# A change to a kernel

A Trainium2 kernel in Tile. Each change is traced through the code before it is run; then its result is given, and at the end why.

## The inputs

From the reference program:

~~~python
D_MODEL = 1024
BATCH = 1
SEQ = 256
DEPTH = 2
N_HEADS = 16
HEAD_DIM = D_MODEL // N_HEADS
ROPE_DIM = HEAD_DIM // 4
ROPE_THETA = 500000.0
ATTN_SCALE = HEAD_DIM ** -0.5
DILATED_PAIRS = ((128, 1), (512, 4), (2048, 16))
N_DIL = len(DILATED_PAIRS)
BAND_BLOCK = 128
MOBA_BLOCK = 256
MOBA_TOPK = 3
MOBA_QCHUNK = 128
D_FF = 2816
CONV_WIDTH = 3
RMS_EPS = 1e-6
N_LAYERS_A = (DEPTH + 1) // 2
N_LAYERS_B = DEPTH // 2
kernel_name = "hybrid_dilated_moba_convffn"
_drawn_inputs = setup_inputs
def setup_inputs(seed: int = 0) -> dict:
    key = jax.random.key(seed)
    ks = jax.random.split(key, 16)
    hd_all = N_HEADS * HEAD_DIM
    def w(k, shape, fan_in):
        return jax.random.normal(k, shape, jnp.float32) * fan_in ** -0.5
    def gain(k, shape):
        return 1.0 + 0.1 * jax.random.normal(k, shape, jnp.float32)
    return {
        'x': jax.random.normal(ks[0], (BATCH, SEQ, D_MODEL), jnp.float32),
        'attn_norm': gain(ks[1], (DEPTH, D_MODEL)),
        'a_w_qkv': w(ks[2], (N_LAYERS_A, D_MODEL, 3 * N_DIL * hd_all), D_MODEL),
        'a_q_norm': gain(ks[3], (N_LAYERS_A, N_DIL, HEAD_DIM)),
        'a_k_norm': gain(ks[4], (N_LAYERS_A, N_DIL, HEAD_DIM)),
        'a_w_o': w(ks[5], (N_LAYERS_A, hd_all, D_MODEL), hd_all),
        'b_w_qkv': w(ks[6], (N_LAYERS_B, D_MODEL, 3 * hd_all), D_MODEL),
        'b_q_norm': gain(ks[7], (N_LAYERS_B, HEAD_DIM)),
        'b_k_norm': gain(ks[8], (N_LAYERS_B, HEAD_DIM)),
        'b_w_o': w(ks[9], (N_LAYERS_B, hd_all, D_MODEL), hd_all),
        'ffn_norm': gain(ks[10], (DEPTH, D_MODEL)),
        'ffn_w_up': w(ks[11], (DEPTH, D_MODEL, 2 * D_FF), D_MODEL),
        'ffn_conv_w': w(ks[12], (DEPTH, CONV_WIDTH, 2 * D_FF), CONV_WIDTH),
        'ffn_conv_b': 0.01 * jax.random.normal(ks[13], (DEPTH, 2 * D_FF), jnp.float32),
        'ffn_w_down': w(ks[14], (DEPTH, D_FF, D_MODEL), D_FF),
    }
def setup_inputs(seed=0):
    import zlib
    import numpy as np
    out = dict(_drawn_inputs(seed))
    spreads = {}
    factors = {'a_q_norm': 2.836,
     'a_k_norm': 2.823,
     'b_q_norm': 3.488,
     'b_k_norm': 3.897,
     'ffn_conv_b': 5.261}
    for name, (base, spread) in spreads.items():
        noise = np.random.default_rng([zlib.crc32(name.encode()), seed]).standard_normal(out[name].shape)
        drawn = base * np.exp(spread * noise) if base else spread * noise
        out[name] = __import__('jax').numpy.asarray(drawn.astype(out[name].dtype))
    for name, factor in factors.items():
        out[name] = (out[name] * factor).astype(out[name].dtype)
    return out
~~~

## The kernel

This version passes the check below.

~~~python
import math
from contextlib import ExitStack
import numpy as np
import concourse.bass as bass
import concourse.tile as tile
from concourse import mybir
from concourse.masks import make_identity
from concourse._compat import with_exitstack
F32 = mybir.dt.float32
F32R = mybir.dt.float32r
I32 = mybir.dt.int32
AF = mybir.ActivationFunctionType
ALU = mybir.AluOpType
AX = mybir.AxisListType
P = 128
D = 1024
S = 256
NH = 16
HD = 64
NG = 3
DFF = 2816
NFB = DFF // P
PK = 8 + 64 + 128 + 2 * 8 * NFB
EPS = 1e-6
HS = 4
SW = HS * HD
NSEC = NH // HS
NEG = -1.0e30
PAIRS = ((128, 1), (512, 4), (2048, 16))
RAW, WB, QB = 3, 8, 5
def r32(ap):
    return ap.bitcast(F32)
class Stream:
    def __init__(self, nc, pool, srcs):
        self.nc, self.pool, self.srcs = nc, pool, srcs
        self.raw, self.parts = [], []
        self.taken = self.free = 0
    def load(self, n=RAW):
        while len(self.raw) < min(len(self.srcs), len(self.parts) + n):
            src = self.srcs[len(self.raw)]
            t = self.pool.tile(list(src.shape), F32, name="raw", bufs=RAW)
            if len(src.shape) > 3 and src.shape[2] > 1:
                for i in range(src.shape[1]):
                    self.nc.sync.dma_start(t[:, i], src[:, i])
            else:
                self.nc.sync.dma_start(t, src)
            self.raw.append(t)
    def pump(self, n=1):
        for _ in range(n):
            if len(self.parts) < min(len(self.srcs), self.free + WB):
                raw = self.raw[len(self.parts)]
                hi = self.pool.tile(list(raw.shape), F32R, name="whi", bufs=WB)
                lo = self.pool.tile(list(raw.shape), F32R, name="wlo", bufs=WB)
                self.nc.scalar.activation(hi, raw, AF.Copy)
                self.nc.vector.tensor_sub(lo, raw, r32(hi))
                self.parts.append((hi, lo))
                self.load()
    def take(self, n):
        while len(self.parts) < self.taken + n:
            k = len(self.parts)
            self.pump()
            assert len(self.parts) > k
        self.taken += n
        return self.parts[self.taken - n:self.taken]
    def release(self, n):
        self.free += n
@with_exitstack
def trunk_kernel(ctx, tc, x, attn_norm, a_w_qkv, a_w_o, b_w_qkv, b_w_o, ffn_norm, ffn_w_up, ffn_w_down,
                 pack, mask_a, mask_b, out):
    nc = tc.nc
    cp = ctx.enter_context(tc.tile_pool(name="cp", bufs=1))
    wp = ctx.enter_context(tc.tile_pool(name="wp", bufs=1))
    bp = ctx.enter_context(tc.tile_pool(name="bp", bufs=1))
    sp = ctx.enter_context(tc.tile_pool(name="sp", bufs=1))
    ps = ctx.enter_context(tc.tile_pool(name="ps", bufs=1, space=bass.MemoryType.PSUM))
    ctx.enter_context(tc.manual_schedule())
    def qkv_cols(w, k0, nk, c0, n, stride):
        row = w.shape[1]
        return bass.AP(tensor=w.tensor, offset=w.offset + k0 * P * row + c0,
                       ap=[[row, P], [P * row, nk], [stride, n], [1, SW]])
    def qkv_units(w, ng):
        h3 = ng * NH * HD
        for sec in range(NSEC):
            for g in range(ng):
                c0 = g * NH * HD + sec * SW
                yield from (qkv_cols(w, 2 * u, 2, c0, 2, h3) for u in range(4))
            c0 = 2 * h3 + sec * SW
            if ng == 3:
                yield from (qkv_cols(w, 2 * u, 2, c0, 2, NH * HD) for u in range(4))
                c0 += 2 * NH * HD
            yield from (qkv_cols(w, 4 * u, 4, c0, 1, SW) for u in range(2))
    OUT_UNITS = ((0, 0), (0, 1), (1, 0), (1, 1), (0, 2), (1, 2), (0, 3), (1, 3))
    def out_units(w):
        wv = w.rearrange("(k p) n -> p k n", p=P)
        for n, u in OUT_UNITS:
            yield wv[:, 2 * u:2 * u + 2, n * 512:(n + 1) * 512]
    NPAIR = NFB // 2
    NT = 3
    def ffn_units(l):
        wu = ffn_w_up[l].rearrange("(k p) n -> p k n", p=P)
        wd = ffn_w_down[l].rearrange("(b p) n -> p b n", p=P)
        for f in range(NPAIR):
            d = 0 < f <= NPAIR - NT
            for j in range(2):
                c0 = j * DFF + f * 2 * P
                yield from (wu[:, 4 * h:4 * h + 4, c0:c0 + 2 * P] for h in range(2))
                if d:
                    yield wd[:, 2 * (f - 1) + j, :]
        for b in range(NFB - 2 * NT, NFB):
            yield wd[:, b, :]
    ws = Stream(nc, wp, [u for l, (q, ng, o) in enumerate(((a_w_qkv[0], NG, a_w_o[0]), (b_w_qkv[0], 1, b_w_o[0])))
                         for it in (qkv_units(q, ng), out_units(o), ffn_units(l)) for u in it])
    now = [0]
    pre, post = {}, {}
    def at(table, dt, fn, *args):
        table.setdefault(now[0] + dt, []).append((fn, args))
    def turn(fn, pumps=1):
        t = now[0]
        ws.pump(pumps)
        for f, a in pre.pop(t, ()):
            f(*a)
        if fn is not None:
            fn()
        for f, a in post.pop(t, ()):
            f(*a)
        now[0] += 1
    xr = cp.tile([P, 2, D], F32, name="xr")
    def gain_row(eng, src, l):
        g = cp.tile([P, D], F32, name="gain", bufs=1)
        eng.dma_start(g, src[l:l + 1, :].to_broadcast([P, D]))
        return g
    nc.sync.dma_start(xr[:, 0, :], x[0, 0:P, :])
    gain = gain_row(nc.sync, attn_norm, 0)
    ident = cp.tile([P, P], F32, name="ident")
    make_identity(nc, ident)
    ws.load(1)
    nc.sync.dma_start(xr[:, 1, :], x[0, P:S, :])
    ws.load()
    pk = cp.tile([P, PK], F32, name="pk")
    nc.gpsimd.dma_start(pk, pack)
    mA = cp.tile([P, 1152], F32, name="mA")
    nc.gpsimd.dma_start(mA, mask_a)
    mB = cp.tile([P, 384], F32, name="mB")
    nc.gpsimd.dma_start(mB, mask_b)
    gcol = pk[:, 0:8].rearrange("p (j g) -> p j g", j=2)
    tab = pk[:, 8:72].rearrange("p (c j d) -> p c j d", c=2, j=2)
    gbf = pk[:, 72:200].rearrange("p (m d) -> p m d", d=16)
    cwT = [pk[:, 200 + l * 176:376 + l * 176] for l in range(2)]
    CG = cp.tile([P, 2, 4, 2, 16], F32, name="CG")
    SG = cp.tile([P, 2, 4, 2, 16], F32, name="SG")
    for c in range(2):
        o = CG[:, c].rearrange("p g j d -> p (g j) d")
        nc.gpsimd.tensor_mul(o, tab[:, c, 0:1, :].to_broadcast([P, 8, 16]), gbf)
        o = SG[:, c].rearrange("p g j d -> p (g j) d")
        nc.gpsimd.tensor_mul(o[:, :, 0:8], tab[:, c, 1:2, 0:8].to_broadcast([P, 8, 8]), gbf[:, :, 8:16])
        nc.gpsimd.tensor_mul(o[:, :, 8:16], tab[:, c, 1:2, 8:16].to_broadcast([P, 8, 8]), gbf[:, :, 0:8])
    gqk = cp.tile([P, 4], F32, name="gqk")
    nc.gpsimd.tensor_mul(gqk, gcol[:, 0, :], gcol[:, 1, :])
    nc.gpsimd.memset(gqk[0:16, :], 1.0)
    nc.gpsimd.memset(gqk[64:80, :], 1.0)
    MAGIC = 1597463007.0
    def rsqrt_heads(ssq, scale):
        e = nc.gpsimd
        shape = [P, 2 * HS]
        v = sp.tile(shape, F32, name="rs_v", bufs=2)
        e.tensor_scalar(v, ssq, scale, EPS, op0=ALU.mult, op1=ALU.add)
        yi = sp.tile(shape, I32, name="rs_y", bufs=2)
        e.tensor_scalar(yi, v.bitcast(I32), -0.5, MAGIC, op0=ALU.mult, op1=ALU.add)
        y = yi.bitcast(F32)
        for _ in range(3):
            t = sp.tile(shape, F32, name="rs_t", bufs=2)
            e.tensor_mul(t, y, y)
            e.tensor_mul(t, t, v)
            e.tensor_scalar(t, t, -0.5, 1.5, op0=ALU.mult, op1=ALU.add)
            y2 = sp.tile(shape, F32, name="rs_y2", bufs=4)
            e.tensor_mul(y2, t, y)
            y = y2
        return y
    def rsqrt_rows(acc, scale):
        w = sp.tile([P, 4], F32, name="rn_v", bufs=2)
        nc.vector.tensor_scalar(w[:, 0:1], acc[:, 0:1], 64 * scale, 64 * EPS, op0=ALU.mult, op1=ALU.add)
        nc.vector.scalar_tensor_tensor(w[:, 1:2], acc[:, 1:2], 64 * scale, w[:, 0:1], op0=ALU.mult, op1=ALU.add)
        yi = sp.tile([P, 1], I32, name="rn_i", bufs=2)
        nc.vector.tensor_scalar(yi, w[:, 1:2].bitcast(I32), -0.5, MAGIC - 2.0 ** 31, op0=ALU.mult, op1=ALU.add)
        nc.vector.tensor_scalar_mul(w[:, 2:3], w[:, 1:2], 0.25)
        nc.vector.tensor_scalar_mul(w[:, 3:4], w[:, 1:2], 0.0625)
        y = yi.bitcast(F32)
        for i in range(3):
            t = sp.tile([P, 1], F32, name="rn_t", bufs=2)
            nc.vector.scalar_tensor_tensor(t, y, w[:, i + 1:i + 2], y, op0=ALU.mult, op1=ALU.mult)
            y2 = sp.tile([P, 1], F32, name="rn_y", bufs=4)
            nc.vector.scalar_tensor_tensor(y2, t, -3.0, y, op0=ALU.add, op1=ALU.mult)
            y = y2
        return y
    class Norm:
        def __init__(self, dst, c, gain):
            self.dst, self.c, self.gain = dst, c, gain
            self.acc = sp.tile([P, 2], F32, name="nacc", bufs=2)
        def square(self, h):
            junk = sp.tile([P, 512], F32, name="sq", bufs=2)
            nc.scalar.activation(junk, xr[:, self.c, h * 512:(h + 1) * 512], AF.Square,
                                 accum_out=self.acc[:, h:h + 1])
        def scale(self):
            r = rsqrt_rows(self.acc, 1.0 / D)
            self.xn = []
            for h in range(2):
                xn = bp.tile([P, 512], F32, name="qk", bufs=4)
                sl = slice(h * 512, (h + 1) * 512)
                nc.vector.scalar_tensor_tensor(xn, xr[:, self.c, sl], r, self.gain[:, sl], op0=ALU.mult, op1=ALU.mult)
                self.xn.append(xn)
        def transpose(self, h):
            t = ps.tile([P, 512], F32, name="acc", bufs=3)
            for k in range(4):
                nc.tensor.transpose(t[:, k * P:(k + 1) * P], self.xn[h][:, k * P:(k + 1) * P], ident)
            split_T(self.dst, h * 4, 4, self.c, t)
        def finish(self):
            self.scale()
            for h in range(2):
                self.transpose(h)
    def split_T(dst, k0, nk, c, src_ps):
        cs = slice(c * P, (c + 1) * P)
        s = src_ps[:, 0:nk * P].rearrange("p (k t) -> p k t", t=P)
        nc.scalar.activation(dst[:, k0:k0 + nk, 0, cs], s, AF.Copy)
        nc.vector.tensor_sub(dst[:, k0:k0 + nk, 1, cs], s, r32(dst[:, k0:k0 + nk, 0, cs]))
    def new_T():
        return cp.tile([P, 8, 2, S], F32R, name="xT", bufs=2)
    def new_acc():
        return ps.tile([P, 512], F32, name="acc", bufs=3)
    def mm3(acc, T, k, c, hi, lo, first, last):
        cs = slice(c * P, (c + 1) * P)
        nc.tensor.matmul(acc, T[:, k, 0, cs], hi, start=first, stop=False)
        nc.tensor.matmul(acc, T[:, k, 1, cs], hi, start=False, stop=False)
        nc.tensor.matmul(acc, T[:, k, 0, cs], lo, start=False, stop=last)
    def attention(xT, ng, g0, mask, first_hook):
        moff = [0, ng * P]
        aT = new_T()
        def product(n, done):
            nk = 4 // n
            nu = 8 // nk
            box = {}
            def part(c, u):
                def go():
                    if c == 0:
                        box[u] = ws.take(2)
                    if u == 0:
                        box["acc"] = new_acc()
                    for i, (hi, lo) in enumerate(box[u]):
                        for kk in range(nk):
                            k = (u + i) * nk + kk
                            mm3(box["acc"][:, 0:n * SW], xT, k, c, hi[:, kk].rearrange("p j n -> p (j n)"),
                                lo[:, kk].rearrange("p j n -> p (j n)"), k == 0, k == 7)
                    if c == 1:
                        ws.release(2)
                    if u + 2 == nu:
                        done(c, box["acc"])
                return go
            for c in range(2):
                for u in range(0, nu, 2):
                    yield part(c, u)
        def qk_block(g, res):
            res.append(None)
            def done(c, acc):
                qk = bp.tile([P, 512], F32, name="qk", bufs=4)
                nc.scalar.activation(qk, acc, AF.Copy)
                sq = sp.tile([P, 512], F32, name="sq", bufs=2)
                nc.scalar.activation(sq, acc, AF.Square)
                at(pre, 1, head_sums, c, qk, sq)
            def head_sums(c, qk, sq):
                ssq = sp.tile([P, 8], F32, name="qssq", bufs=2)
                nc.vector.tensor_reduce(ssq, sq.rearrange("p (h d) -> p h d", d=HD), axis=AX.X, op=ALU.add)
                at(pre, 1, rotate, c, qk, rsqrt_heads(ssq, 1.0 / HD))
            def rotate(c, qk, rs):
                t3 = qk.rearrange("p (h d) -> p h d", d=HD)
                nc.vector.tensor_mul(t3, t3, rs[:, :, None].to_broadcast([P, 8, HD]))
                t4 = qk.rearrange("p (j h d) -> p j h d", j=2, d=HD)
                ra = sp.tile([P, 2, HS, 16], F32, name="ra", bufs=1)
                rb = sp.tile([P, 2, HS, 16], F32, name="rb", bufs=1)
                cg = CG[:, c, g0 + g]
                sg = SG[:, c, g0 + g]
                nc.vector.tensor_mul(ra, t4[:, :, :, 0:16], cg[:, :, None, :].to_broadcast([P, 2, HS, 16]))
                for lo_, hi_ in ((0, 8), (8, 0)):
                    nc.vector.tensor_mul(rb[:, :, :, lo_:lo_ + 8], t4[:, :, :, hi_:hi_ + 8],
                                         sg[:, :, None, lo_:lo_ + 8].to_broadcast([P, 2, HS, 8]))
                nc.vector.tensor_add(t4[:, :, :, 0:16], ra, rb)
                at(post, 1, transpose, c, qk)
            def transpose(c, qk):
                if c == 0:
                    res[g] = (bp.tile([P, 2, 2, P], F32, name="qkT0", bufs=3),
                              bp.tile([P, 2, 2, P], F32R, name="qT1", bufs=QB),
                              bp.tile([P, 2, 2, S], F32R, name="kT", bufs=QB))
                t0, q1, kT = res[g]
                tp = new_acc()
                for i in range(4):
                    nc.tensor.transpose(tp[:, i * P:(i + 1) * P], qk[:, i * P:(i + 1) * P], ident)
                q = tp[:, 0:2 * P].rearrange("p (r t) -> p r t", r=2)
                k = tp[:, 2 * P:4 * P].rearrange("p (r t) -> p r t", r=2)
                gk = gqk[:, g0 + g:g0 + g + 1]
                cs = slice(c * P, (c + 1) * P)
                nc.scalar.activation(kT[:, :, 0, cs], k, AF.Copy, scale=gk)
                if c == 0:
                    nc.scalar.activation(t0[:, 0], q, AF.Copy)
                    nc.scalar.activation(t0[:, 1], k, AF.Copy, scale=gk)
                else:
                    nc.scalar.activation(q1[:, 0], q, AF.Copy)
                    nc.vector.tensor_sub(q1[:, 1], q, r32(q1[:, 0]))
                nc.vector.scalar_tensor_tensor(kT[:, :, 1, cs], k, gk, r32(kT[:, :, 0, cs]),
                                               op0=ALU.mult, op1=ALU.subtract)
            yield from product(2, done)
        def v_block(n, res):
            chunks = [[None, None] for _ in range(n)]
            res.extend(chunks)
            def done(c, acc):
                t = bp.tile([P, n * SW], F32, name=f"v{n}", bufs=4)
                nc.scalar.activation(t, acc[:, 0:n * SW], AF.Copy)
                for i in range(n):
                    chunks[i][c] = t[:, i * SW:(i + 1) * SW]
            yield from product(n, done)
        O, den = {}, {}
        def step_A(sec, c, heads, qkT, v):
            nb = c + 1
            w = nb * P
            n = ng * w
            Sp = ps.tile([P, 1024], F32, name="S", bufs=1)
            off = {h: (h % 2) * 512 + i // 2 * n if len(heads) > 1 else 0 for i, h in enumerate(heads)}
            for i in range(0, len(heads), 2):
                for g in range(ng):
                    for a, b in ((0, 0), (1, 0), (0, 1))[0:1 if c == 0 else 3]:
                        for h in heads[i:i + 2]:
                            pr, e = divmod(h, 2)
                            rows = slice(e * HD, (e + 1) * HD)
                            t0, q1, kT = qkT[g]
                            o = Sp[:, off[h] + g * w:off[h] + (g + 1) * w]
                            if c == 0:
                                nc.tensor.matmul(o, t0[rows, 0, pr], t0[rows, 1, pr], start=True, stop=True)
                            else:
                                nc.tensor.matmul(o, q1[rows, a, pr], kT[rows, pr, b], start=(a + b == 0),
                                                 stop=(b == 1))
            at(pre, 1, step_E, sec, c, heads, v, Sp, off, n, nb)
        def step_E(sec, c, heads, v, Sp, off, n, nb):
            if heads[0] == 0:
                den[sec, c] = sp.tile([P, HS], F32, name="den", bufs=4)
            sm = bp.tile([P, 768], F32, name="sm", bufs=2)
            mx = sp.tile([P, len(heads)], F32, name="mx", bufs=3)
            nb_ = sp.tile([P, len(heads)], F32, name="nbias", bufs=3)
            for i, h in enumerate(heads):
                sl = slice(i * n, (i + 1) * n)
                nc.vector.tensor_tensor_reduce(
                    out=sm[:, sl], in0=Sp[:, off[h]:off[h] + n], in1=mask[:, moff[c]:moff[c] + n], op0=ALU.add,
                    op1=ALU.max, scale=1.0, scalar=-3.0e38, accum_out=mx[:, i:i + 1])
                nc.vector.tensor_scalar_mul(nb_[:, i:i + 1], mx[:, i:i + 1], -(HD ** -0.5))
                nc.scalar.activation(sm[:, sl], sm[:, sl], AF.Exp, bias=nb_[:, i:i + 1], scale=HD ** -0.5,
                                     accum_out=den[sec, c][:, h:h + 1])
            at(post, 1, step_T, sec, c, heads, v, sm, n, nb)
        def step_T(sec, c, heads, v, sm, n, nb):
            tot = n * len(heads)
            Tp = ps.tile([P, 1024], F32, name="PT", bufs=1)
            for b in range(tot // P):
                nc.tensor.transpose(Tp[:, b * P:(b + 1) * P], sm[:, b * P:(b + 1) * P], ident)
            at(pre, 1, step_V, sec, c, heads, v, Tp, tot, nb)
        def step_V(sec, c, heads, v, Tp, tot, nb):
            pT = bp.tile([P, 768], F32, name="pT", bufs=2)
            nc.scalar.activation(pT[:, 0:tot], Tp[:, 0:tot], AF.Copy)
            at(post, 1, step_C, sec, c, heads, v, pT, nb)
        def step_C(sec, c, heads, v, pT, nb):
            if heads[0] == 0:
                O[sec, c] = ps.tile([P, 512], F32, name="O", bufs=1)
            nblk = ng * nb
            for i, h in enumerate(heads):
                for b in range(nblk):
                    g, kc = divmod(b, nb)
                    bb = i * nblk + b
                    nc.tensor.matmul(O[sec, c][:, h * HD:(h + 1) * HD], pT[:, bb * P:(bb + 1) * P],
                                     v[g][kc][:, h * HD:(h + 1) * HD], start=(b == 0), stop=(b == nblk - 1))
            if heads[-1] == HS - 1:
                at(pre, 1, step_N, sec, c)
        def step_N(sec, c):
            rd = sp.tile([P, HS], F32, name="rd", bufs=2)
            nc.vector.reciprocal(rd, den[sec, c])
            o = bp.tile([P, SW], F32, name="at", bufs=2)
            nc.vector.tensor_mul(o.rearrange("p (h d) -> p h d", d=HD),
                                 O[sec, c][:, 0:SW].rearrange("p (h d) -> p h d", d=HD),
                                 rd[:, :, None].to_broadcast([P, HS, HD]))
            at(post, 0, step_X, sec, c, o)
        def step_X(sec, c, o):
            tp = new_acc()
            for k in range(2):
                nc.tensor.transpose(tp[:, k * P:(k + 1) * P], o[:, k * P:(k + 1) * P], ident)
            split_T(aT, sec * 2, 2, c, tp)
        if ng == 3:
            plan = [(13, 0, (0, 1)), (16, 0, (2, 3))] + [(19 + 3 * h, 1, (h,)) for h in range(HS)]
            last = [(13, 0, (0, 1)), (15, 0, (2, 3))] + [(17 + 2 * h, 1, (h,)) for h in range(HS)]
        else:
            plan = [(5, 0, (0, 1, 2, 3)), (7, 1, (0, 1)), (9, 1, (2, 3))]
            last = plan
        base = now[0]
        for sec in range(NSEC):
            qk, v = [], []
            for s, c, heads in (plan if sec < NSEC - 1 else last):
                at(post, s, step_A, sec, c, heads, qk, v)
            gens = [qk_block(g, qk) for g in range(ng)] + ([v_block(2, v)] if ng == 3 else []) + [v_block(1, v)]
            for gen in gens:
                for fn in gen:
                    hook = first_hook.pop(now[0] - base, None)
                    if hook:
                        hook()
                    turn(fn)
        return aT
    def out_proj(aT, gain, dst, ng):
        acc, units = {}, {}
        norms = [Norm(dst, c, gain) for c in range(2)]
        def piece(c, *idx):
            def go():
                for n, u in idx:
                    if c == 0:
                        units[n, u] = ws.take(1)[0]
                    hi, lo = units[n, u]
                    if u == 0:
                        acc[n] = new_acc()
                    for kk in range(2):
                        k = 2 * u + kk
                        mm3(acc[n], aT, k, c, hi[:, kk], lo[:, kk], k == 0, k == 7)
                    if c == 1:
                        ws.release(1)
                    if u == 3:
                        sl = xr[:, c, n * 512:(n + 1) * 512]
                        nc.vector.tensor_add(sl, acc[n], sl)
                        norms[c].square(n)
                        if n == 1:
                            norms[c].scale()
                            if c == 0:
                                at(post, 2, norms[c].transpose, 0)
                                at(post, 2, norms[c].transpose, 1)
            return go
        U = OUT_UNITS
        if ng == 3:
            order = [(0, U[0:2]), (0, U[2:4]), (0, U[4:5]), (0, U[5:6]), (0, U[6:8])]
            order += [(1, U[i:i + 1]) for i in range(6)] + [(1, U[6:8])]
        else:
            order = [(0, U[0:1]), (0, U[1:2]), (0, U[2:4]), (0, U[4:5]), (0, U[5:6]), (0, U[6:8])]
            order += [(1, U[0:2]), (1, U[2:4]), (1, U[4:6]), (1, U[6:8])]
        for c, idx in order:
            turn(piece(c, *idx))
        for h in range(2):
            norms[1].transpose(h)
    def ffn(xT, l, end):
        cw = cwT[l]
        dacc = [ps.tile([P, 1024], F32, name=n, bufs=1) for n in ("S", "PT")]
        acts, dw = {}, {}
        def up(f, j, e, st):
            def go():
                if e == 0:
                    st["u"], st["acc"] = ws.take(2), new_acc()
                    st["t"] = bp.tile([P, 512], F32, name="qk", bufs=4)
                o = st["acc"][:, e * S:(e + 1) * S]
                for k in range(8):
                    hi, lo = st["u"][k // 4]
                    es = slice(e * P, (e + 1) * P)
                    nc.tensor.matmul(o, hi[:, k % 4, es], xT[:, k, 0], start=(k == 0), stop=False)
                    nc.tensor.matmul(o, hi[:, k % 4, es], xT[:, k, 1], start=False, stop=False)
                    nc.tensor.matmul(o, lo[:, k % 4, es], xT[:, k, 0], start=False, stop=(k == 7))
                if e == 1:
                    ws.release(2)
                at(pre, 1, conv, f, j, e, st)
            return go
        def conv(f, j, e, st):
            b = j * NFB + 2 * f + e
            u = st["acc"][:, e * S:(e + 1) * S]
            t = st["t"][:, e * S:(e + 1) * S]
            nc.scalar.activation(t, u, AF.Identity, bias=cw[:, 132 + b:133 + b], scale=cw[:, 88 + b:89 + b])
            nc.vector.scalar_tensor_tensor(t[:, 1:S], u[:, 0:S - 1], cw[:, 44 + b:45 + b], t[:, 1:S],
                                           op0=ALU.mult, op1=ALU.add)
            nc.vector.scalar_tensor_tensor(t[:, 2:S], u[:, 0:S - 2], cw[:, b:b + 1], t[:, 2:S],
                                           op0=ALU.mult, op1=ALU.add)
            if e == 1:
                if j == 0:
                    nc.scalar.activation(st["t"], st["t"], AF.Silu)
                    acts[f] = st["t"]
                else:
                    g = acts[f]
                    nc.vector.tensor_mul(g, g, st["t"])
                    ah = bp.tile([P, 2, 512], F32R, name="kT", bufs=QB)
                    nc.scalar.activation(ah[:, 0], g, AF.Copy)
                    nc.vector.tensor_sub(ah[:, 1], g, r32(ah[:, 0]))
                    acts[f] = ah
        def down(b, c, ns=(0, 1)):
            f, e = divmod(b, 2)
            cs = slice(e * S + c * P, e * S + (c + 1) * P)
            if b not in dw:
                dw[b] = ws.take(1)[0]
            hi, lo = dw[b]
            for n in ns:
                o = dacc[c][:, n * 512:(n + 1) * 512]
                sl = slice(n * 512, (n + 1) * 512)
                nc.tensor.matmul(o, acts[f][:, 0, cs], hi[:, sl], start=(b == 0), stop=False)
                nc.tensor.matmul(o, acts[f][:, 1, cs], hi[:, sl], start=False, stop=False)
                nc.tensor.matmul(o, acts[f][:, 0, cs], lo[:, sl], start=False, stop=(b == NFB - 1))
            if c == 1 and ns[-1] == 1:
                ws.release(1)
        def downs(b):
            def go():
                for c in range(2):
                    down(b, c)
            return go
        for f in range(NPAIR):
            for j in range(2):
                st = {}
                for e in range(2):
                    turn(up(f, j, e, st))
                if 0 < f <= NPAIR - NT:
                    turn(downs(2 * (f - 1) + j))
        rest = list(range(NFB - 2 * NT, NFB))
        def tail(c, bs, ns):
            def go():
                for b in bs:
                    down(b, c, ns)
                if bs[-1] == NFB - 1:
                    for n in ns:
                        sl = slice(n * 512, (n + 1) * 512)
                        nc.vector.tensor_add(xr[:, c, sl], dacc[c][:, sl], xr[:, c, sl])
                        end(c, n)
            return go
        turn(tail(0, rest[0:2], (0, 1)))
        turn(tail(0, rest[2:4], (0, 1)))
        turn(tail(0, rest[4:], (0,)))
        turn(tail(0, rest[4:], (1,)))
        for n in range(2):
            turn(tail(1, rest[0:3], (n,)))
            turn(tail(1, rest[3:], (n,)))
    xT = new_T()
    norms = [Norm(xT, c, gain) for c in range(2)]
    def start():
        norms[1].square(0)
        norms[1].square(1)
    def ready(n):
        for h in range(2):
            n.transpose(h)
    for h in range(2):
        norms[0].square(h)
    norms[0].scale()
    ready(norms[0])
    ws.pump(2)
    start()
    aT = attention(xT, NG, 0, mA, {1: norms[1].scale, 2: lambda: ready(norms[1])})
    gain = gain_row(nc.gpsimd, ffn_norm, 0)
    xT = new_T()
    out_proj(aT, gain, xT, NG)
    gain = gain_row(nc.gpsimd, attn_norm, 1)
    xT2 = new_T()
    norms2 = [Norm(xT2, c, gain) for c in range(2)]
    def end0(c, n):
        norms2[c].square(n)
        if n == 1:
            norms2[c].scale()
            if c == 0:
                at(post, 3, ready, norms2[0])
    ffn(xT, 0, end0)
    aT = attention(xT2, 1, 3, mB, {2: lambda: ready(norms2[1])})
    gain = gain_row(nc.gpsimd, ffn_norm, 1)
    xT = new_T()
    out_proj(aT, gain, xT, 1)
    def end1(c, n):
        sl = slice(n * 512, (n + 1) * 512)
        nc.sync.dma_start(out[0, c * P:(c + 1) * P, sl], xr[:, c, sl])
    ffn(xT, 1, end1)
_INS = ["x", "attn_norm", "a_w_qkv", "a_w_o", "b_w_qkv", "b_w_o", "ffn_norm", "ffn_w_up", "ffn_w_down"]
def _rope():
    f = np.float32
    inv = f(500000.0) ** (-np.arange(0, 16, 2, dtype=f) / f(16))
    ang = np.arange(S, dtype=f)[:, None] * inv.astype(f)[None, :]
    cos, sin = np.cos(ang).astype(f), np.sin(ang).astype(f)
    return np.stack([np.concatenate([cos, cos], 1), np.concatenate([-sin, sin], 1)], 1)
def _pack(a_q_norm, a_k_norm, b_q_norm, b_k_norm, ffn_conv_w, ffn_conv_b):
    g = np.stack([np.concatenate([a_q_norm[0], b_q_norm]), np.concatenate([a_k_norm[0], b_k_norm])])
    col = np.tile(g.transpose(2, 0, 1).reshape(HD, 8), (2, 1))
    tab = _rope().reshape(2, P, 32).transpose(1, 0, 2).reshape(P, 64)
    rows = np.broadcast_to(g[:, :, 0:16].transpose(1, 0, 2).reshape(1, 128), (P, 128))
    taps = np.concatenate([ffn_conv_w, ffn_conv_b[:, None]], 1).reshape(2, 4 * 2 * NFB, P)
    return np.concatenate([col, tab, rows, taps[0].T, taps[1].T], 1)
def _constants():
    f = np.float32
    t = np.arange(S)[:, None]
    s = np.arange(S)[None, :]
    d = t - s
    ms = [(d >= 0) & (d % dil == 0) & (d <= w) for w, dil in PAIRS]
    add = [np.where(m, f(0), f(NEG)).astype(f) for m in ms]
    mask_a = np.concatenate([m[:P, :P] for m in add] + [m[P:, :] for m in add], 1)
    caus = np.where(d >= 0, f(0), f(NEG)).astype(f)
    mask_b = np.concatenate([caus[:P, :P], caus[P:, :]], 1)
    return {"mask_a": mask_a, "mask_b": mask_b}
def kernel(**inputs):
    import concourse.bacc as _bacc
    from concourse.bass_utils import run_bass_kernel_spmd as _run
    nc = _bacc.Bacc("TRN2", target_bir_lowering=False, num_devices=1)
    arrays, args = {}, []
    inputs = {k: np.asarray(v) for k, v in inputs.items()}
    small = ("a_q_norm", "a_k_norm", "b_q_norm", "b_k_norm", "ffn_conv_w", "ffn_conv_b")
    more = {"pack": _pack(*(inputs[k] for k in small)), **_constants()}
    for name in _INS + list(more):
        a = np.ascontiguousarray(more[name] if name in more else inputs[name])
        arrays[f"in_{name}_dram"] = a
        args.append(nc.dram_tensor(f"in_{name}_dram", a.shape, mybir.dt.from_np(a.dtype), kind="ExternalInput").ap())
    args.append(nc.dram_tensor("out_0_dram", (1, S, D), F32, kind="ExternalOutput").ap())
    with tile.TileContext(nc) as tc:
        trunk_kernel(tc, *args)
    r = _run(nc, [arrays], core_ids=[0])
    return r.results[0]["out_0_dram"]
~~~

## The check

Each version is built for the chip and then run in the instruction-level simulator with its race detector on. The run must end, and the outputs must be finite and agree with the reference within bounds. A version can fail by a data race, a semaphore race, a deadlock, NaN or inf, wrong values, a read of memory that it has not written, or a refusal by the build. The simulator fills memory that was never written with NaN and refuses most reads of bytes that still belong to an earlier tile. Tile gives a tile its slot at its first write; tiles of one tag take their slots in the order in which the code first writes them, while other ready work may be reordered; a deadlock over slots is found when the kernel is built.

## Change 1, to the kernel above

~~~diff
--- before.py
+++ after.py
@@ -27,7 +27,7 @@
 NSEC = NH // HS
 NEG = -1.0e30
 PAIRS = ((128, 1), (512, 4), (2048, 16))
-RAW, WB, QB = 3, 8, 5
+RAW, WB, QB, AHEAD = 4, 8, 5, 5
 def r32(ap):
     return ap.bitcast(F32)
 class Stream:
@@ -104,19 +104,22 @@
             for j in range(2):
                 c0 = j * DFF + f * 2 * P
                 yield from (wu[:, 4 * h:4 * h + 4, c0:c0 + 2 * P] for h in range(2))
-                if d:
-                    yield wd[:, 2 * (f - 1) + j, :]
+            if d:
+                yield from (wd[:, 2 * (f - 1) + j, :] for j in range(2))
         for b in range(NFB - 2 * NT, NFB):
             yield wd[:, b, :]
     ws = Stream(nc, wp, [u for l, (q, ng, o) in enumerate(((a_w_qkv[0], NG, a_w_o[0]), (b_w_qkv[0], 1, b_w_o[0])))
                          for it in (qkv_units(q, ng), out_units(o), ffn_units(l)) for u in it])
     now = [0]
-    pre, post = {}, {}
+    first, pre, post = {}, {}, {}
     def at(table, dt, fn, *args):
         table.setdefault(now[0] + dt, []).append((fn, args))
-    def turn(fn, pumps=1):
+    def turn(fn, pump=True):
         t = now[0]
-        ws.pump(pumps)
+        for f, a in first.pop(t, ()):
+            f(*a)
+        if pump:
+            ws.pump(1 if len(ws.parts) - ws.taken >= AHEAD else 2)
         for f, a in pre.pop(t, ()):
             f(*a)
         if fn is not None:
@@ -167,13 +170,19 @@
         yi = sp.tile(shape, I32, name="rs_y", bufs=2)
         e.tensor_scalar(yi, v.bitcast(I32), -0.5, MAGIC, op0=ALU.mult, op1=ALU.add)
         y = yi.bitcast(F32)
-        for _ in range(3):
+        for cubic in (True, False):
             t = sp.tile(shape, F32, name="rs_t", bufs=2)
+            s = sp.tile(shape, F32, name="rs_s", bufs=2)
+            y2 = sp.tile(shape, F32, name="rs_y2", bufs=2)
             e.tensor_mul(t, y, y)
             e.tensor_mul(t, t, v)
-            e.tensor_scalar(t, t, -0.5, 1.5, op0=ALU.mult, op1=ALU.add)
-            y2 = sp.tile(shape, F32, name="rs_y2", bufs=4)
-            e.tensor_mul(y2, t, y)
+            if cubic:
+                e.tensor_scalar(s, t, 0.375, -1.25, op0=ALU.mult, op1=ALU.add)
+                e.tensor_mul(s, s, t)
+                e.tensor_scalar(s, s, 1.875, None, op0=ALU.add)
+            else:
+                e.tensor_scalar(s, t, -0.5, 1.5, op0=ALU.mult, op1=ALU.add)
+            e.tensor_mul(y2, s, y)
             y = y2
         return y
     def rsqrt_rows(acc, scale):
@@ -188,7 +197,7 @@
         for i in range(3):
             t = sp.tile([P, 1], F32, name="rn_t", bufs=2)
             nc.vector.scalar_tensor_tensor(t, y, w[:, i + 1:i + 2], y, op0=ALU.mult, op1=ALU.mult)
-            y2 = sp.tile([P, 1], F32, name="rn_y", bufs=4)
+            y2 = sp.tile([P, 1], F32, name="rn_y", bufs=2)
             nc.vector.scalar_tensor_tensor(y2, t, -3.0, y, op0=ALU.add, op1=ALU.mult)
             y = y2
         return y
@@ -231,7 +240,7 @@
         nc.tensor.matmul(acc, T[:, k, 0, cs], hi, start=first, stop=False)
         nc.tensor.matmul(acc, T[:, k, 1, cs], hi, start=False, stop=False)
         nc.tensor.matmul(acc, T[:, k, 0, cs], lo, start=False, stop=last)
-    def attention(xT, ng, g0, mask, first_hook):
+    def attention(xT, ng, g0, mask, chunk1):
         moff = [0, ng * P]
         aT = new_T()
         def product(n, done):
@@ -264,7 +273,7 @@
                 nc.scalar.activation(qk, acc, AF.Copy)
                 sq = sp.tile([P, 512], F32, name="sq", bufs=2)
                 nc.scalar.activation(sq, acc, AF.Square)
-                at(pre, 1, head_sums, c, qk, sq)
+                at(first, 1, head_sums, c, qk, sq)
             def head_sums(c, qk, sq):
                 ssq = sp.tile([P, 8], F32, name="qssq", bufs=2)
                 nc.vector.tensor_reduce(ssq, sq.rearrange("p (h d) -> p h d", d=HD), axis=AX.X, op=ALU.add)
@@ -310,7 +319,7 @@
             chunks = [[None, None] for _ in range(n)]
             res.extend(chunks)
             def done(c, acc):
-                t = bp.tile([P, n * SW], F32, name=f"v{n}", bufs=4)
+                t = bp.tile([P, n * SW], F32, name=f"v{n}", bufs=5 - n)
                 nc.scalar.activation(t, acc[:, 0:n * SW], AF.Copy)
                 for i in range(n):
                     chunks[i][c] = t[:, i * SW:(i + 1) * SW]
@@ -320,8 +329,11 @@
             nb = c + 1
             w = nb * P
             n = ng * w
-            Sp = ps.tile([P, 1024], F32, name="S", bufs=1)
-            off = {h: (h % 2) * 512 + i // 2 * n if len(heads) > 1 else 0 for i, h in enumerate(heads)}
+            S2 = [ps.tile([P, 512], F32, name="S", bufs=2) for _ in range(2)]
+            if len(heads) > 1:
+                place = {(h, g): (h % 2, i // 2 * n + g * w) for i, h in enumerate(heads) for g in range(ng)}
+            else:
+                place = {(h, g): divmod(g * w, 512) for h in heads for g in range(ng)}
             for i in range(0, len(heads), 2):
                 for g in range(ng):
                     for a, b in ((0, 0), (1, 0), (0, 1))[0:1 if c == 0 else 3]:
@@ -329,37 +341,50 @@
                             pr, e = divmod(h, 2)
                             rows = slice(e * HD, (e + 1) * HD)
                             t0, q1, kT = qkT[g]
-                            o = Sp[:, off[h] + g * w:off[h] + (g + 1) * w]
+                            m, off = place[h, g]
+                            o = S2[m][:, off:off + w]
                             if c == 0:
                                 nc.tensor.matmul(o, t0[rows, 0, pr], t0[rows, 1, pr], start=True, stop=True)
                             else:
                                 nc.tensor.matmul(o, q1[rows, a, pr], kT[rows, pr, b], start=(a + b == 0),
                                                  stop=(b == 1))
-            at(pre, 1, step_E, sec, c, heads, v, Sp, off, n, nb)
-        def step_E(sec, c, heads, v, Sp, off, n, nb):
+            at(pre, 1, step_E, sec, c, heads, v, S2, n, nb)
+        def step_E(sec, c, heads, v, S2, n, nb):
             if heads[0] == 0:
                 den[sec, c] = sp.tile([P, HS], F32, name="den", bufs=4)
             sm = bp.tile([P, 768], F32, name="sm", bufs=2)
-            mx = sp.tile([P, len(heads)], F32, name="mx", bufs=3)
-            nb_ = sp.tile([P, len(heads)], F32, name="nbias", bufs=3)
+            mx = sp.tile([P, 4], F32, name="mx", bufs=2)
+            nb_ = sp.tile([P, 4], F32, name="nbias", bufs=2)
+            def masked(o, m, src, mcol, width):
+                nc.vector.tensor_tensor_reduce(
+                    out=sm[:, o:o + width], in0=src, in1=mask[:, mcol:mcol + width], op0=ALU.add, op1=ALU.max,
+                    scale=1.0, scalar=-3.0e38, accum_out=mx[:, m:m + 1])
             for i, h in enumerate(heads):
                 sl = slice(i * n, (i + 1) * n)
-                nc.vector.tensor_tensor_reduce(
-                    out=sm[:, sl], in0=Sp[:, off[h]:off[h] + n], in1=mask[:, moff[c]:moff[c] + n], op0=ALU.add,
-                    op1=ALU.max, scale=1.0, scalar=-3.0e38, accum_out=mx[:, i:i + 1])
-                nc.vector.tensor_scalar_mul(nb_[:, i:i + 1], mx[:, i:i + 1], -(HD ** -0.5))
+                if len(heads) > 1:
+                    o = i // 2 * n
+                    masked(i * n, i, S2[h % 2][:, o:o + n], moff[c], n)
+                    nc.vector.tensor_scalar_mul(nb_[:, i:i + 1], mx[:, i:i + 1], -(HD ** -0.5))
+                else:
+                    masked(0, 0, S2[0], moff[c], 512)
+                    masked(512, 1, S2[1][:, 0:n - 512], moff[c] + 512, n - 512)
+                    nc.vector.tensor_scalar(nb_[:, 0:1], mx[:, 0:1], mx[:, 1:2], -(HD ** -0.5), op0=ALU.max,
+                                            op1=ALU.mult)
                 nc.scalar.activation(sm[:, sl], sm[:, sl], AF.Exp, bias=nb_[:, i:i + 1], scale=HD ** -0.5,
                                      accum_out=den[sec, c][:, h:h + 1])
             at(post, 1, step_T, sec, c, heads, v, sm, n, nb)
         def step_T(sec, c, heads, v, sm, n, nb):
             tot = n * len(heads)
-            Tp = ps.tile([P, 1024], F32, name="PT", bufs=1)
+            Tp = [ps.tile([P, 512], F32, name="PT", bufs=2) for _ in range((tot + 511) // 512)]
             for b in range(tot // P):
-                nc.tensor.transpose(Tp[:, b * P:(b + 1) * P], sm[:, b * P:(b + 1) * P], ident)
+                o = b % 4 * P
+                nc.tensor.transpose(Tp[b // 4][:, o:o + P], sm[:, b * P:(b + 1) * P], ident)
             at(pre, 1, step_V, sec, c, heads, v, Tp, tot, nb)
         def step_V(sec, c, heads, v, Tp, tot, nb):
             pT = bp.tile([P, 768], F32, name="pT", bufs=2)
-            nc.scalar.activation(pT[:, 0:tot], Tp[:, 0:tot], AF.Copy)
+            for i, t in enumerate(Tp):
+                w = min(512, tot - i * 512)
+                nc.scalar.activation(pT[:, i * 512:i * 512 + w], t[:, 0:w], AF.Copy)
             at(post, 1, step_C, sec, c, heads, v, pT, nb)
         def step_C(sec, c, heads, v, pT, nb):
             if heads[0] == 0:
@@ -376,11 +401,11 @@
         def step_N(sec, c):
             rd = sp.tile([P, HS], F32, name="rd", bufs=2)
             nc.vector.reciprocal(rd, den[sec, c])
-            o = bp.tile([P, SW], F32, name="at", bufs=2)
+            o = bp.tile([P, SW], F32, name="at", bufs=1)
             nc.vector.tensor_mul(o.rearrange("p (h d) -> p h d", d=HD),
                                  O[sec, c][:, 0:SW].rearrange("p (h d) -> p h d", d=HD),
                                  rd[:, :, None].to_broadcast([P, HS, HD]))
-            at(post, 0, step_X, sec, c, o)
+            at(post, 0 if sec == NSEC - 1 else 1, step_X, sec, c, o)
         def step_X(sec, c, o):
             tp = new_acc()
             for k in range(2):
@@ -392,18 +417,21 @@
         else:
             plan = [(5, 0, (0, 1, 2, 3)), (7, 1, (0, 1)), (9, 1, (2, 3))]
             last = plan
-        base = now[0]
         for sec in range(NSEC):
             qk, v = [], []
             for s, c, heads in (plan if sec < NSEC - 1 else last):
-                at(post, s, step_A, sec, c, heads, qk, v)
+                at(post, s + (1 if sec == 0 and ng == 1 and c == 1 else 0), step_A, sec, c, heads, qk, v)
             gens = [qk_block(g, qk) for g in range(ng)] + ([v_block(2, v)] if ng == 3 else []) + [v_block(1, v)]
-            for gen in gens:
-                for fn in gen:
-                    hook = first_hook.pop(now[0] - base, None)
-                    if hook:
-                        hook()
-                    turn(fn)
+            fns = [fn for gen in gens for fn in gen]
+            if sec == 0:
+                n = 4 if ng == 3 else 3
+                lead = fns[0:2] + fns[4:4 + n // 2]
+                fns = lead + [chunk1] + fns[2:4] + fns[4 + n // 2:]
+            for fn in fns:
+                if fn is chunk1:
+                    chunk1()
+                else:
+                    turn(fn, sec > 0 or fn not in lead)
         return aT
     def out_proj(aT, gain, dst, ng):
         acc, units = {}, {}
@@ -434,17 +462,17 @@
         U = OUT_UNITS
         if ng == 3:
             order = [(0, U[0:2]), (0, U[2:4]), (0, U[4:5]), (0, U[5:6]), (0, U[6:8])]
-            order += [(1, U[i:i + 1]) for i in range(6)] + [(1, U[6:8])]
+            order += [(1, ((n, u),)) for n in range(2) for u in range(3)] + [(1, U[6:8])]
         else:
             order = [(0, U[0:1]), (0, U[1:2]), (0, U[2:4]), (0, U[4:5]), (0, U[5:6]), (0, U[6:8])]
-            order += [(1, U[0:2]), (1, U[2:4]), (1, U[4:6]), (1, U[6:8])]
+            order += [(1, U[0:2]), (1, (U[4], U[2])), (1, (U[3], U[5])), (1, U[6:8])]
         for c, idx in order:
             turn(piece(c, *idx))
         for h in range(2):
             norms[1].transpose(h)
     def ffn(xT, l, end):
         cw = cwT[l]
-        dacc = [ps.tile([P, 1024], F32, name=n, bufs=1) for n in ("S", "PT")]
+        dacc = [[ps.tile([P, 512], F32, name=t, bufs=2) for _ in range(2)] for t in ("S", "PT")]
         acts, dw = {}, {}
         def up(f, j, e, st):
             def go():
@@ -460,18 +488,20 @@
                     nc.tensor.matmul(o, lo[:, k % 4, es], xT[:, k, 0], start=False, stop=(k == 7))
                 if e == 1:
                     ws.release(2)
-                at(pre, 1, conv, f, j, e, st)
+                    at(first if f == NPAIR - 1 and j else pre, 1, conv, f, j, st)
             return go
-        def conv(f, j, e, st):
-            b = j * NFB + 2 * f + e
-            u = st["acc"][:, e * S:(e + 1) * S]
-            t = st["t"][:, e * S:(e + 1) * S]
-            nc.scalar.activation(t, u, AF.Identity, bias=cw[:, 132 + b:133 + b], scale=cw[:, 88 + b:89 + b])
-            nc.vector.scalar_tensor_tensor(t[:, 1:S], u[:, 0:S - 1], cw[:, 44 + b:45 + b], t[:, 1:S],
-                                           op0=ALU.mult, op1=ALU.add)
-            nc.vector.scalar_tensor_tensor(t[:, 2:S], u[:, 0:S - 2], cw[:, b:b + 1], t[:, 2:S],
-                                           op0=ALU.mult, op1=ALU.add)
-            if e == 1:
+        def conv(f, j, st):
+            t = st["t"]
+            us = [st["acc"][:, e * S:(e + 1) * S] for e in range(2)]
+            ts = [t[:, e * S:(e + 1) * S] for e in range(2)]
+            bs = [j * NFB + 2 * f + e for e in range(2)]
+            for u, o, b in zip(us, ts, bs):
+                nc.scalar.activation(o, u, AF.Identity, bias=cw[:, 132 + b:133 + b], scale=cw[:, 88 + b:89 + b])
+            for d, first_tap in ((1, 44), (2, 0)):
+                for u, o, b in zip(us, ts, bs):
+                    nc.vector.scalar_tensor_tensor(o[:, d:S], u[:, 0:S - d], cw[:, first_tap + b:first_tap + b + 1],
+                                                   o[:, d:S], op0=ALU.mult, op1=ALU.add)
+            if True:
                 if j == 0:
                     nc.scalar.activation(st["t"], st["t"], AF.Silu)
                     acts[f] = st["t"]
@@ -489,7 +519,7 @@
                 dw[b] = ws.take(1)[0]
             hi, lo = dw[b]
             for n in ns:
-                o = dacc[c][:, n * 512:(n + 1) * 512]
+                o = dacc[c][n]
                 sl = slice(n * 512, (n + 1) * 512)
                 nc.tensor.matmul(o, acts[f][:, 0, cs], hi[:, sl], start=(b == 0), stop=False)
                 nc.tensor.matmul(o, acts[f][:, 1, cs], hi[:, sl], start=False, stop=False)
@@ -506,8 +536,8 @@
                 st = {}
                 for e in range(2):
                     turn(up(f, j, e, st))
-                if 0 < f <= NPAIR - NT:
-                    turn(downs(2 * (f - 1) + j))
+                    if j == 1 and 0 < f <= NPAIR - NT:
+                        turn(downs(2 * (f - 1) + e))
         rest = list(range(NFB - 2 * NT, NFB))
         def tail(c, bs, ns):
             def go():
@@ -516,7 +546,7 @@
                 if bs[-1] == NFB - 1:
                     for n in ns:
                         sl = slice(n * 512, (n + 1) * 512)
-                        nc.vector.tensor_add(xr[:, c, sl], dacc[c][:, sl], xr[:, c, sl])
+                        nc.vector.tensor_add(xr[:, c, sl], dacc[c][n], xr[:, c, sl])
                         end(c, n)
             return go
         turn(tail(0, rest[0:2], (0, 1)))
@@ -540,7 +570,8 @@
     ready(norms[0])
     ws.pump(2)
     start()
-    aT = attention(xT, NG, 0, mA, {1: norms[1].scale, 2: lambda: ready(norms[1])})
+    norms[1].scale()
+    aT = attention(xT, NG, 0, mA, lambda: ready(norms[1]))
     gain = gain_row(nc.gpsimd, ffn_norm, 0)
     xT = new_T()
     out_proj(aT, gain, xT, NG)
@@ -554,7 +585,7 @@
             if c == 0:
                 at(post, 3, ready, norms2[0])
     ffn(xT, 0, end0)
-    aT = attention(xT2, 1, 3, mB, {2: lambda: ready(norms2[1])})
+    aT = attention(xT2, 1, 3, mB, lambda: ready(norms2[1]))
     gain = gain_row(nc.gpsimd, ffn_norm, 1)
     xT = new_T()
     out_proj(aT, gain, xT, 1)
~~~

### Trace

1. The hunks in order.
- `RAW` goes 3→4 and `AHEAD=5` is new.
- The FFN stream yields both `wd` units after both `wu` pairs.
- `turn` gains a `first` table and a pump of 1 or 2.
- `rsqrt_heads` becomes one cubic and one Newton step, with a new tag `rs_s` and `rs_y2` at 2; `rn_y` goes to 2.
- `head_sums` moves to `first`. `v2` gets 3 buffers and `at` gets 1.
- `S` and `PT` become two one-bank tiles each. `step_E` splits a 768-wide row, and `mx`/`nbias` become [P,4] with 2 buffers.
- `step_X` moves one turn later except in the last section.
- Section 0 is reordered around `chunk1`. The c=1 order of `out_proj` changes.
- `conv` handles both halves, and `downs` sits after each `e` of j=1.
- `norms[1].scale` is called before attention.

2. SBUF total per partition, since it is tight.
- cp: xr 8192, gain 4096, ident 512, pk 2208, mA 4608, mB 1536, CG+SG 2048, gqk 32, xT 32768, making 56000.
- wp: raw 16384, whi+wlo 65536, running total 137920.
- bp: qk 8, qkT0 6, qT1 10, kT 20, v2 6, v1 4, sm 6, pT 6, at 1 KiB = 68608, total 206528.
- sp: sq 4096, ra+rb 1024, and small tags about 1024 even at 32 bytes a tile. Total 212672.
- The Trainium skill's SBUF page gives about 208 KiB usable. It fits, with under 200 bytes left.

3. PSUM: S 2, PT 2, acc 3, O 1 is 8 banks. `dacc` takes the same four S and PT slots after attention's last use. That closes.

4. Does the stream order match the takes? For f=1 the units are wu×2, wu×2, wd0, wd1. The takes are `up(1,0)` 2, `up(1,1)` 2, `downs(0)` 1, `downs(1)` 1. The last downs is b=15 at f=8, and the tail takes 16..21. They match.

5. Can `take` trip its assert? Lead of layer A is `fns[0:2] + fns[4:6]`, c=0 of g0 and g1: 8 units held with `WB`=8, and part 7 is allowed since 7 < 0+8. Layer B holds 4+2. The out projection holds 8. No assert fires.

6. Releases are now out of order. At `downs` e=0 the two wu units taken before it remain in use, yet `free` advances by one. A run with 5 ahead reaches `parts - free` = 7 before `up(f,1,1)`, so one more part is allocated while the wu units still have reads to come.
- Live tiles: the eight-slot tag has one slot whose tile, the wd unit, has no readers left, so a free-pool slot exists.
- If slots rotated instead, the ACT write would wait on the PE reads of `up(f,1,1)`. Those need only parts already split and an acc tile already allocated, so there is no cycle.
- In `out_proj`, (0,2) is released before (1,0) in the same way; the live count never exceeds 8. The acc tile for (1,0) comes from transposes whose `split_T` readers were issued two turns earlier.

7. Section 0, layer A: g0 c0 in turns 0-1, g1 c0 in 2-3, `chunk1`, g0 c1 in 4-5, g1 c1 in 6-7, g2 from 8. Transposes land at 4, 6, 8, 10, 12, 14. `step_A` at 13 needs c=0 of g2, set at 12; the one at 19 needs 14. The `qk` tag holds two xn of `norms[1]` until `chunk1`, and the two earlier xn slots serve turns 1 and 3. Chunk 1 of xT is written before turn 4 reads it.

8. Layer B section 0: g0 c1 ends at turn 4 and is transposed at 7. The c=1 `step_A` moves to 8 and 10 by the added 1, so it reads written `q1` and `kT`.

9. Does that shift collide with `at`, bufs=1? Section 0, c=1, second: A10, E11, T12, V13, C14, N15, X16 (post). Section 1, c=0: A11, E12, T13, V14, C15, N16 (pre). N16 writes a new `at` tile before X16, later in the code, has transposed the old one, so the DVE write waits for PE.
- PE in turn 16 runs the v block of section 2, whose parts are already split, then the q/k transpose, whose `rotate` ran at 15 before N16, then X16.
- `tp` for X16 needs an acc slot. Turn 16 allocates three acc tiles in all: v, q/k transpose and X. The third can take the slot of the q/k accumulator finished at turn 15, read only by ACT.
- ACT in turn 16 waits on DVE only for E16, whose step is queued by A15 before C15 queues N16, so it precedes N16.
- PE therefore reaches X16 without DVE passing N16. The wait resolves because other engines may go ahead. How `manual_schedule` walks engines is not printed, so some doubt stays.
- Elsewhere: layer B section 1 has X21 before N22; layer A has X34 before N39.

10. v2 with 3 slots: section 0's pair is read until C32. The next c=0 tile comes at 31 in the third slot, and c=1 at 33 after C32.

11. O with one slot: N15 (pre) precedes C15 (post), N16 precedes C17. S: E11 (pre) precedes A11 (post). PT: V13 precedes T13.

12. Scores. Pairs: (h%2, i//2·n+g·w), read at `S2[h%2][:, o:o+n]` with n = ng·w; these agree. Singles: g0 at (0,0), g1 at (0,256), g2 at (1,0); masked reads of 512 and 256 cover 768. Row tiles 0 and 64 of a pair write different banks, as the PSUM page of the Trainium skill requires for row tiles. Each o finishes its three matmuls before the next `start=True` in its bank. The bias is max(m0,m1)·-0.125, and columns 0 and 1 are both written first.

13. PT: 768 columns use 4+2 blocks in two tiles, copied 512 and 256; 512 uses one.

14. Cubic step: 1.875 - 1.25t + 0.375t² is the right third-order factor; 3.4% error becomes about 1e-4, then about 1e-8. `rs_y2` is read by `rotate` one turn before the next `head_sums` can come. `rn_y` at 2: the third value overwrites the first, last read when making the second.

15. `conv`: both activations fill t before the taps, and taps d=1 then d=2 keep the columns `cw[44+b]` and `cw[b]`. The last conv runs in `first` of the first tail turn, before b=20 is used.

16. Weighing: no wrong value, unwritten read or overflow was found. The riskiest access is N16's write of the single `at` slot before X16 reads it. It is closed by PE's path to `step_X`, which needs nothing DVE does after N16. The SBUF margin is small but positive. The forecast is a pass, with a slot deadlock as the main alternative.

Verdict before the run: it passes the check (chance of passing: 80 in 100).

### Result

The version passed the check.

## Why change 1 passed

A near version read memory that it had not written, or went out of bounds:

~~~text
RuntimeError: Attempt to read data for sbuf tensor xT_197 (id: 52) accessed memory that's uninitialized
~~~

From that version to this one:

~~~diff
--- before.py
+++ after.py
@@ -406,5 +406,5 @@
                                  O[sec, c][:, 0:SW].rearrange("p (h d) -> p h d", d=HD),
                                  rd[:, :, None].to_broadcast([P, HS, HD]))
-            at(post, 1, step_X, sec, c, o)
+            at(post, 0 if sec == NSEC - 1 else 1, step_X, sec, c, o)
         def step_X(sec, c, o):
             tp = new_acc()
@@ -421,5 +421,5 @@
             qk, v = [], []
             for s, c, heads in (plan if sec < NSEC - 1 else last):
-                at(post, s, step_A, sec, c, heads, qk, v)
+                at(post, s + (1 if sec == 0 and ng == 1 and c == 1 else 0), step_A, sec, c, heads, qk, v)
             gens = [qk_block(g, qk) for g in range(ng)] + ([v_block(2, v)] if ng == 3 else []) + [v_block(1, v)]
             fns = [fn for gen in gens for fn in gen]
~~~

The tightest place is the write of the last section's columns of `aT` before `out_proj` reads them, kept by `at(post, 0 if sec == NSEC - 1 else 1, step_X, sec, c, o)`.

In layer A a section has 18 turns. The last single head has A at 23, then E24, T25, V26, C27, N28, and X in post 28. `out_proj` starts at 18 and its `(1, U[6:8])` piece runs at 29, reading k=6,7, which only section 3 writes.

In layer B a section has 6 turns. X falls in post 10 and post 14, and the reads of k=6,7 come at 11 and 15.

With `at(post, 1, step_X, ...)`, X moves to post 29, 11 and 15, just after those reads. `aT` comes from `new_T()`, whose tag is `xT`, so the message's `xT_197` is likely layer A's `aT`; the message does not name the pair.

The `step_A` delay closes a second unwritten read (not run): layer B's c=1 q/k is transposed in post 7, behind an undelayed `step_A` queued earlier in post 7. Those tiles are `qT1` and `kT`, so the message is not theirs.

The rule, from the message: a tile's bytes must be written before a matmul reads them.

On a chip. No chip run of this version is shown, and a pass in the simulator leaves that open.

The trace in hindsight. The forecast was right, but the deciding place was never tested: no step sets the last section's `step_X` against the `out_proj` reads. Step 9 counts X only for earlier sections, and step 16 names the `at` slot as riskiest. Step 8 does close the second risk, with 7 against 8 and 10.

Step 6 is false for layer B: "The acc tile for (1,0) comes from transposes". There `(1, (U[4], U[2]))` runs at turn 13, before the transposes in post 13; it holds for layer A, 24 against 26.

Steps 6 and 9 leaned on unprinted slot and `manual_schedule` behaviour, and step 2 on 32 bytes per small tile. The pass settles that the build accepts the space and finds no slot deadlock.

To carry over. When a deferred step moves by one turn, count the turn of its write and of the first read in the following phase, above all for the last section, where the consumer follows at once.
